# A change to a kernel

A Trainium2 kernel in raw Bass for eight cores. Each change is traced through the code before it is run; then its result is given, and at the end why.

## The inputs

From the reference program:

~~~python
D_MODEL = 1024
BATCH = 4
SEQ = 4096
DEPTH = 1
CHUNK = 64
HEAD_DIM = 64
FOX_HEADS = 8
FOX_WIDTH = FOX_HEADS * HEAD_DIM
SGU_GROUPS = 8
SGU_GROUP_DIM = 64
SGU_WIDTH = SGU_GROUPS * SGU_GROUP_DIM
SGU_LEN = 128
Q_BLOCK = 128
N_BRANCH = 2
D_FF = 4 * D_MODEL
IN_COLS = 3 * FOX_WIDTH + FOX_HEADS + 2 * SGU_WIDTH + N_BRANCH * D_MODEL
EPS = 1e-6
kernel_name = "hybrid_fox_gmlp_gated_block"
def setup_inputs(seed: int = 0) -> dict:
    key = jax.random.key(seed)
    ks = jax.random.split(key, 16)
    f32 = jnp.float32
    nrm = lambda k, shape, fan_in: jax.random.normal(k, shape, f32) * (fan_in ** -0.5)
    return {
        "x": jax.random.normal(ks[0], (BATCH, SEQ, D_MODEL), f32),
        "norm1_g": 1.0 + 0.02 * jax.random.normal(ks[1], (DEPTH, D_MODEL), f32),
        "w_in": nrm(ks[2], (DEPTH, D_MODEL, IN_COLS), D_MODEL),
        "b_f": jax.random.uniform(ks[3], (DEPTH, FOX_HEADS), f32, 1.0, 3.0),
        "ln_v_g": 1.0 + 0.02 * jax.random.normal(ks[4], (DEPTH, SGU_WIDTH), f32),
        "ln_v_b": 0.02 * jax.random.normal(ks[5], (DEPTH, SGU_WIDTH), f32),
        "w_sgu": nrm(ks[6], (DEPTH, SGU_GROUPS, SGU_LEN, SGU_LEN), SGU_LEN),
        "b_sgu": 1.0 + 0.1 * jax.random.normal(ks[7], (DEPTH, SGU_GROUPS, SGU_LEN), f32),
        "w_a": nrm(ks[8], (DEPTH, FOX_WIDTH, D_MODEL), FOX_WIDTH),
        "w_b": nrm(ks[9], (DEPTH, SGU_WIDTH, D_MODEL), SGU_WIDTH),
        "w_o": nrm(ks[10], (DEPTH, D_MODEL, D_MODEL), D_MODEL),
        "norm2_g": 1.0 + 0.02 * jax.random.normal(ks[11], (DEPTH, D_MODEL), f32),
        "w_up": nrm(ks[12], (DEPTH, D_MODEL, D_FF), D_MODEL),
        "w_down": nrm(ks[13], (DEPTH, D_FF, D_MODEL), D_FF),
        "normf_g": 1.0 + 0.02 * jax.random.normal(ks[14], (D_MODEL,), f32),
    }
~~~

## The kernel

This version passes the check below. Parts that the changes do not touch are left out, as marked.

~~~python
import contextlib
from collections import deque
import numpy as np
import concourse.bass as bass
import concourse.mybir as mybir
from concourse.bass_utils import run_bass_kernel_spmd
F32 = mybir.dt.float32
BF16 = mybir.dt.bfloat16
AF = mybir.ActivationFunctionType
ALU = mybir.AluOpType
D = 1024
T = 2048
NH = 8
# ... lines 14 to 37 left out
class Sched:
# ... lines 39 to 82 left out
    def emit(self, stack):
# ... lines 84 to 86 left out
        for e in self.ENGS:
            c = 0
            for o in self.ops[e]:
                if o.dma:
                    b = o.sem
                    if id(b) not in bufsems:
                        bufsems[id(b)] = stack.enter_context(nc.semaphore("d_" + b.name))
# ... lines 94 to 123 left out
KB = 1024
OFF_P = 0
OFF_T = 9 * KB
OFF_W = 19 * KB
OFF_HO = 43 * KB
OFF_VP = 75 * KB
# ... lines 130 to 132 left out
OFF_PT = 147 * KB + 512
# ... lines 134 to 138 left out
OFF_AS = 205 * KB + 512
OFF_MG = OFF_KP
# ... lines 141 to 145 left out
def build():
    nc = bass.Bass("TRN2", target_bir_lowering=False)
    dt_in = lambda n, s: nc.dram_tensor(n, s, F32, kind="ExternalInput").ap()
# ... lines 149 to 152 left out
    wmrg_d = dt_in("wmrg", [8, 128, 24 * 128])
# ... lines 154 to 165 left out
    qind_d = dt_in("qind", [NIND, T])
    out_d = nc.dram_tensor("out", [4, 128, 8 * 512], F32, kind="ExternalOutput").ap()
    scrt_d = nc.dram_tensor("scrt", [4, 128, 4096], BF16, kind="Internal").ap()
    scrk_d = nc.dram_tensor("scrk", [NH * NAUG, 4096], BF16, kind="Internal").ap()
    scrq_d = nc.dram_tensor("scrq", [NH * NAUG, T], BF16, kind="Internal").ap()
    st = contextlib.ExitStack()
    with st:
# ... lines 173 to 177 left out
        def reg(name, segs, parts=(0, 128)):
            assert name not in Bn, name
            b = Buf(name)
            for n2, (segs2, parts2) in ext.items():
                if parts[0] < parts2[1] and parts2[0] < parts[1]:
                    if any(o1 < o2 + l2 and o2 < o1 + l1 for o1, l1 in segs for o2, l2 in segs2):
                        b.alias.append(Bn[n2])
                        Bn[n2].alias.append(b)
# ... lines 186 to 188 left out
        def B(name):
            return Bn[name]
        def at(name, cols, dt, off, bufs=True, parts=(0, 128)):
            nb = cols * (4 if dt == F32 else 2)
            assert off + nb <= ARENA, name
            t = nc.alloc_sbuf_tensor_at(name, [128, cols], dt, offset=base + off)
            if bufs:
                reg(name, [(off, nb)], parts)
            return t
        pcur = [OFF_P]
        def palloc(name, cols, dt):
# ... lines 200 to 202 left out
            assert pcur[0] <= OFF_T
# ... lines 204 to 211 left out
        lng = palloc("lng", 512, F32)
        wsTb = palloc("wsTb", 8 * 128, BF16)
# ... lines 214 to 223 left out
        rstd = [at("rstd%d" % i, 512, F32, OFF_T + 2 * KB * i) for i in range(2)]
        yst = [at("yst%d" % i, 512, BF16, OFF_T + (4 + i) * KB) for i in range(2)]
        spt_all = at("spt_all", 256, F32, OFF_T + 6 * KB, False)
        for i in range(8):
            reg("spt%d" % i, [(OFF_T + 6 * KB + 128 * i, 128)])
        sm = OFF_T + 7 * KB
# ... lines 230 to 241 left out
        WV, WK, WQ = [at(n, 4096, BF16, OFF_W + 8 * KB * i) for i, n in enumerate(("WV", "WK", "WQ"))]
        hown = at("hown", 8 * T, BF16, OFF_HO, False)
        hprev = at("hprev", 8 * 512, BF16, OFF_HP, False)
        for kc in range(8):
            for I in range(4):
                reg("ho%d_%d" % (kc, I), [(OFF_HO + (kc * T + I * 512) * 2, 1024)])
            reg("hp%d" % kc, [(OFF_HP + kc * 1024, 1024)])
        VP = at("VP", 32 * 516, BF16, OFF_VP, False)
        reg("VPo", [(OFF_VP, 32 * 516 * 2)])
        for b_ in range(32):
            reg("VP%d" % b_, [(OFF_VP + b_ * 1032, 1032)])
        QT = at("QT", 4 * T, BF16, OFF_QT, False)
        for p in range(4):
            for I in range(4):
                reg("QT%d_%d" % (p, I), [(OFF_QT + (p * T + I * 512) * 2, 1024)])
                reg("ya%d_%d" % (p, I), [(OFF_QT + (p * T + I * 512) * 2, 1024)])
        yaT = QT
        KpT = [at("KpT%d" % i, 4096, BF16, OFF_KP + 8 * KB * i, False) for i in range(2)]
        QpT = [at("QpT%d" % i, T, BF16, OFF_QP + 4 * KB * i, False) for i in range(2)]
# ... lines 261 to 265 left out
        PT = [at("PT%d" % i, 1024, BF16, OFF_PT + 2 * KB * i) for i in range(3)]
        xbuf = [at("xbuf%d" % i, 8 * 512, F32, OFF_X0 + 16 * KB * i, False) for i in range(2)]
        for i in range(2):
            for hf in range(4):
                reg("xb%d%d" % (i, hf), [(OFF_X0 + 16 * KB * i + 4 * KB * hf, 4 * KB)])
        sq = at("sq", 8 * 512, BF16, OFF_SQ, False)
        for kc in range(8):
            reg("sq%d" % kc, [(OFF_SQ + KB * kc, KB)])
        kst = [at("kst%d" % i, 512, BF16, OFF_KS + KB * i) for i in range(4)]
        astg = [at("astg%d" % i, 512, BF16, OFF_AS + KB * i) for i in range(2)]
        WU, WSV = [at(n, 4096, BF16, OFF_W + 8 * KB * i) for i, n in enumerate(("WU", "WSV"))]
# ... lines 277 to 289 stand in the diff
        mergedT = at("mergedT", 8 * T, BF16, OFF_MG, False)
# ... lines 291 to 298 stand in the diff
            for I in range(4):
                reg("x1_%d_%d" % (dc, I), [(OFF_HO + (dc * T + I * 512) * 4, 2048)])
        h2T = at("h2T", 8 * T, BF16, OFF_H2, False)
        for kc in range(8):
            for I in range(4):
                reg("h2_%d_%d" % (kc, I), [(OFF_H2 + (kc * T + I * 512) * 2, 1024)])
        sq2 = at("sq2", 8 * 512, BF16, OFF_QT, False)
        for kc in range(8):
            reg("sq2_%d" % kc, [(OFF_QT + kc * 1024, 1024)])
        fup = [at("fup0", 4096, BF16, OFF_QT + 8 * KB), at("fup1", 4096, BF16, OFF_W)]
# ... lines 309 to 311 left out
        for i in range(2):
            for fc in range(4):
                reg("aT%d_%d" % (i, fc), [(OFF_MG + 4 * KB * i + fc * 1024, 1024)])
                reg("rl%d_%d" % (i, fc), [(OFF_MG + 8 * KB + 8 * KB * i + fc * 2048, 2048)])
        rs2 = at("rs2", 512, F32, OFF_T)
        ostg = [at("ostg%d" % i, 512, F32, OFF_T + 2 * KB * (i + 1)) for i in range(4)]
        pss = nc.alloc_psum_tensor("pss", [128, 8 * 512], F32)
        def ps(b, n=1):
            return pss[:, b * 512:(b + n) * 512]
        PB = []
# ... lines 322 to 324 left out
        for n_ in ["scrk%d" % i for i in range(8)] + ["scrq%d" % i for i in range(4)] + ["scrt%d_%d" % (p, i) for p in range(4) for i in range(8)]:
            Bn[n_] = Buf(n_)
        def mm(out, lhsT, rhs, start, stop, r, w):
            S.op("pe", lambda e, a=(out, lhsT, rhs, start, stop): e.matmul(a[0], a[1], a[2], start=a[3], stop=a[4]), r, w)
        def act(out, in_, func, r, w, scale=1.0, bias=None):
            if bias is None:
                S.op("act", lambda e, a=(out, in_, func, scale): e.activation(out=a[0], in_=a[1], func=a[2], scale=a[3]), r, w)
            else:
                S.op("act", lambda e, a=(out, in_, func, scale, bias): e.activation(out=a[0], in_=a[1], func=a[2], scale=a[3], bias=a[4]), r, w)
        def acopy(out, in_, r, w):
            S.op("act", lambda e, a=(out, in_): e.copy(a[0], a[1]), r, w)
        def tt(eng, out, in0, in1, op, r, w):
            S.op(eng, lambda e, a=(out, in0, in1, op): e.tensor_tensor(a[0], a[1], a[2], a[3]), r, w)
# ... lines 338 to 344 left out
        def memset(eng, ap, v, w, r=()):
            S.op(eng, lambda e, a=(ap, v): e.memset(a[0], a[1]), r, w)
        def ld(eng, out, in_, wbuf, r=()):
            S.dma(eng, lambda e, a=(out, in_): e.dma_start(out=a[0], in_=a[1]), r, [wbuf], wbuf)
        order = []
        for I in range(4):
            order += [(1, I), (0, I)]
        def xload(pos, eng="pool"):
            own, I = order[pos]
            src = xown_d if own else xprev_d
            i_ = pos % 2
            for hf in range(4):
                bf = B("xb%d%d" % (i_, hf))
                S.dma(eng, lambda e, a=(xbuf[i_][:, hf * 1024:(hf + 1) * 1024], src[I, :, hf * 1024:(hf + 1) * 1024]): e.dma_start(out=a[0], in_=a[1]),
                      [], [bf], bf if eng == "pool" else Buf("xs%d" % hf))
        memset("dve", epsT[:], EPS, [B("epsT")])
        ld("act", gains[:], gains_d[:, :], B("gains"))
        ld("act", bfb[:], bf_d[0:1, :].broadcast_to([128, 32]), B("bfb"))
        xload(0, "sp")
        ld("pool", onesb[:], cst_d[:, 256:384], B("onesb"))
        ld("pool", wf[:], wf_d[:, :], B("wf"))
        ld("pool", WV[:], wproj_d[0], B("WV"), [B("xb03")])
        xload(1)
        ld("pool", WK[:], wproj_d[1], B("WK"))
        ld("pool", WQ[:], wproj_d[2], B("WQ"))
        ld("sp", bexp[0:32, :], bexp_d[:, 0:32], B("bexp"))
        ld("sp", trif[:], cst_d[:, 128:256], B("trif"), [B("xb13")])
        ld("sp", onesf[:], cst_d[:, 256:384], B("onesf"))
        ld("pool", identb[:], cst_d[:, 0:128], B("identb"))
        ld("pool", trimaskb[:], cst_d[:, 384:512], B("trimaskb"))
        for kb in range(2):
            ld("pool", KpT[kb][64 + NAUG:KROWS, :], kind_d[:, :], B("Ki%d" % kb))
            ld("pool", QpT[kb][64 + NAUG:KROWS, :], qind_d[:, :], B("Qi%d" % kb))
        VP4 = VP[:, :].rearrange("p (b q c) -> p b q c", q=4, c=129)
        memset("dve", VP4[:, :, :, 64], 1.0, [B("VPo")])
# ... lines 380 to 386 left out
        def hsl(pos, kc, c0, n):
            own, I = order[pos]
            if own:
                return hown[:, kc * T + I * 512 + c0:kc * T + I * 512 + c0 + n]
            return hprev[:, kc * 512 + c0:kc * 512 + c0 + n]
        def hbuf(pos, kc):
            own, I = order[pos]
            return B("ho%d_%d" % (kc, I)) if own else B("hp%d" % kc)
# ... lines 395 to 402 left out
        def later(n, fn):
            late.append([n, fn])
# ... lines 405 to 407 left out
        def sq_q(pos):
            i_ = pos % 2
            def mk(kc):
                return (0.0, lambda: act(sq[:, kc * 512:(kc + 1) * 512], xbuf[i_][:, kc * 512:(kc + 1) * 512], AF.Square,
                                         [B("xb%d%d" % (i_, kc // 2))], [B("sq%d" % kc)]))
            return [mk(kc) for kc in range(8)]
        rdone, fdone = set(), set()
        def rms_q(pos):
            i_ = pos % 2
            c = {}
            def q(j):
                if j == 0:
                    c["b"] = fbank()
                pb = c["b"]
                for kc in range(4 * j, 4 * j + 4):
                    mm(ps(pb), onesb[:], sq[:, kc * 512:(kc + 1) * 512], kc == 0, kc == 7, [B("sq%d" % kc), B("onesb")], [PB[pb]])
                if j == 1:
                    def fin():
                        act(rstd[i_][:], ps(pb), AF.Ln, [PB[pb], B("epsT")], [B("rstd%d" % i_)], scale=1.0 / 1024.0, bias=epsT[:, 0:1])
                        act(rstd[i_][:], rstd[i_][:], AF.Exp, [B("rstd%d" % i_)], [B("rstd%d" % i_)], scale=-0.5)
                        rdone.add(pos)
                    later(1, fin)
            return [(4 * PASS, lambda: q(0)), (4 * PASS, lambda: q(1))]
        def stt_q(pos):
            i_ = pos % 2
            def mk(kc):
                return (0.0, lambda: stt_1(pos, kc))
            return [mk(kc) for kc in range(8)]
# ... lines 436 to 451 left out
        def v_q(pos, blk):
            own, I = order[pos]
            gb = (4 * own + I) * 4 + blk
            def mms(pv, kc):
                mm(ps(pv), hsl(pos, kc, blk * 128, 128), WV[:, kc * 512:(kc + 1) * 512], kc == 0, kc == 7, [hbuf(pos, kc), B("WV")], [PB[pv]])
            def evict(pv):
                pv4 = ps(pv).rearrange("p (q e d) -> p q e d", e=2, d=64)
                cp("dve", VP4[:, gb, :, 0:64], pv4[:, :, 0, :], [PB[pv]], [B("VP%d" % gb)])
                cp("dve", VP4[:, gb, :, 65:129], pv4[:, :, 1, :], [PB[pv]], [B("VP%d" % gb)])
            return unit_q(mms, evict)
        def f_q(pos):
            own, I = order[pos]
            ci = 4 * own + I
            def q():
                pb = fbank()
                for blk in range(4):
                    for kc in range(8):
                        mm(pss[:, pb * 512 + blk * 8:pb * 512 + blk * 8 + 8], hsl(pos, kc, blk * 128, 128), wf[:, kc * 8:(kc + 1) * 8],
                           kc == 0, kc == 7, [hbuf(pos, kc), B("wf")], [PB[pb]])
                tt("dve", zt[:], pss[:, pb * 512:pb * 512 + 32], bfb[:], ALU.add, [PB[pb], B("bfb")], [B("zt")])
                def fin():
                    act(et[:], zt[:], AF.Exp, [B("zt")], [B("et")], scale=-1.0)
                    act(spt_all[:, ci * 32:(ci + 1) * 32], et[:], AF.Ln, [B("et")], [B("spt%d" % ci)], bias=1.0)
                    fdone.add(pos)
                later(2, fin)
            return [(0.85, q)]
        ksn = [0]
        def kq_q(pos, p, isq):
            own, I = order[pos]
            ci = 4 * own + I
            wt, wn = (WQ, "WQ") if isq else (WK, "WK")
            def mms(pb, kc):
                mm(ps(pb), wt[:, kc * 512 + p * 128:kc * 512 + (p + 1) * 128], hsl(pos, kc, 0, 512), kc == 0, kc == 7, [hbuf(pos, kc), B(wn)], [PB[pb]])
            def evict(pb):
                if isq:
                    cp("dve", QT[:, p * T + I * 512:p * T + (I + 1) * 512], ps(pb), [PB[pb]], [B("QT%d_%d" % (p, I))])
                else:
                    ki = ksn[0] % 4
                    ksn[0] += 1
                    cp("dve", kst[ki][:], ps(pb), [PB[pb]], [B("kst%d" % ki)])
                    S.dma("sp", lambda e, a=(scrt_d[p, :, ci * 512:(ci + 1) * 512], kst[ki][:]): e.dma_start(out=a[0], in_=a[1]),
                          [B("kst%d" % ki)], [B("scrt%d_%d" % (p, ci))], B("kst%d" % ki))
            return unit_q(mms, evict)
# ... lines 495 to 499 left out
        def fin_tot(c):
            def q():
# ... lines 502 to 504 left out
                for h in range(8):
                    mm(pss[0:32, pb * 512 + h:pb * 512 + h + 1], sp3[:, :, h], onesf[:, 0:1], True, True, SPA + [B("onesf")], [PB[pb]])
                cp("dve", totT[0:32, :], pss[0:32, pb * 512:pb * 512 + 8], [PB[pb]], [B("totT")])
                t_b = totT[0:32, :].unsqueeze(1).broadcast_to([32, 4, 8])
                for o in range(2):
                    b0 = 16 * o + 4 * c
                    tt("dve", xfin[0:32, o * 32:(o + 1) * 32].rearrange("p (b h) -> p b h", h=8),
                       bexp[0:32, b0:b0 + 4].unsqueeze(2).broadcast_to([32, 4, 8]), t_b, ALU.mult, [B("bexp"), B("totT")], [B("xfin")])
            return [(0.5, q)]
        def fin_cum(c):
            def q():
                pb = fbank()
                o = pss[:, pb * 512:pb * 512 + 64]
                mm(o, trif[:], spo[:, :, c * 32:(c + 1) * 32], True, False, [B("trif"), B("spt%d" % c), B("spt%d" % (4 + c))], [PB[pb]])
                mm(o, onesf[0:32, :], xfin[0:32, :], False, True, [B("onesf"), B("xfin")], [PB[pb]])
                cp("dve", hia[:], o, [PB[pb]], [B("hia")])
                tt("dve", r1a[:], o, hia[:], ALU.subtract, [PB[pb], B("hia")], [B("r1a")])
                cp("dve", loa[:], r1a[:], [B("r1a")], [B("loa")])
                tt("dve", r2a[:], r1a[:], loa[:], ALU.subtract, [B("r1a"), B("loa")], [B("r2a")])
                cp("dve", lo2a[:], r2a[:], [B("r2a")], [B("lo2a")])
                for j, (tb, tn) in enumerate(((hia, "hia"), (loa, "loa"), (lo2a, "lo2a"))):
                    v = tb[:, :].rearrange("p (b h) -> p b h", h=8)
                    cp("dve", AK4[:, :, :, 3 + j], v, [B(tn)], [B("AK")])
                    ts("dve", AQ4[:, :, :, j], v[:, 4:8, :], -8.0, None, ALU.mult, ALU.bypass, [B(tn)], [B("AQ")])
            return [(0.5, q)]
        ac = [0]
        def fin_tr(c, kind):
            def q():
# ... lines 533 to 536 left out
                for b4 in range(4):
                    mm(pss[0:48, pb * 512 + b4 * 128:pb * 512 + (b4 + 1) * 128], src[:, (b0 + b4) * 48:(b0 + b4 + 1) * 48], identb[:], True, True,
# ... lines 539 to 547 left out
        def headload(n):
            I, h = divmod(n, NH)
            kb, p, r0 = n % 2, h // 2, 64 * (h % 2)
            w = 512 * (I + 1)
            o2 = lambda ap: ap.rearrange("p (o t) -> p o t", o=2)[:, :, 0:w]
            cs = [o * 4 + i for o in range(2) for i in range(I + 1)]
            qs = slice(I * 512, (I + 1) * 512)
            ld("sp", o2(KpT[kb][0:64, :]), o2(scrt_d[p, r0:r0 + 64, :]), B("Kd%d" % kb), [B("scrt%d_%d" % (p, ci)) for ci in cs])
            ld("sp", QpT[kb][0:64, qs], QT[r0:r0 + 64, p * T + I * 512:p * T + (I + 1) * 512], B("Qd%d" % kb), [B("QT%d_%d" % (p, I))])
            ld("sp", o2(KpT[kb][64:64 + NAUG, :]), o2(scrk_d[h * NAUG:(h + 1) * NAUG, :]), B("Ka%d" % kb), [B("scrk%d" % ci) for ci in cs])
            ld("sp", QpT[kb][64:64 + NAUG, qs], scrq_d[h * NAUG:(h + 1) * NAUG, qs], B("Qa%d" % kb), [B("scrq%d" % I)])
        def lg_q(dc, I, j):
            li = (dc * 4 + I) * 2 + j
            wg = Wg[dc % 2]
            def mms(pb, kc):
                mm(ps(pb), wg[:, j * 1024 + kc * 128:j * 1024 + (kc + 1) * 128], hown[:, kc * T + I * 512:kc * T + (I + 1) * 512], kc == 0, kc == 7,
                   [B("Wg%d" % (dc % 2)), B("ho%d_%d" % (kc, I))], [PB[pb]])
            def evict(pb):
                cp("dve", lg[li][:], ps(pb), [PB[pb]], [B("lg%d" % li)])
            return unit_q(mms, evict)
        def gload(dc):
            ld("pool", Wg[dc % 2][:], wmrg_d[dc][:, 1024:3072], B("Wg%d" % (dc % 2)))
        def sv_q(b):
            I, q_ = divmod(b, 4)
            def mms(pb, kc):
                mm(ps(pb), hown[:, kc * T + b * 128:kc * T + (b + 1) * 128], WSV[:, kc * 512:(kc + 1) * 512], kc == 0, kc == 7,
                   [B("ho%d_%d" % (kc, I)), B("WSV")], [PB[pb]])
            def evict(pb):
                gt, gB = g32[b % 4], B("g32%d" % (b % 4))
                s6, s6B, b4 = st6[b % 2], B("st6%d" % (b % 2)), b % 4
                act(gt[:], ps(pb), AF.Gelu, [PB[pb]], [gB])
                S.op("dve", lambda e, a=(s6[:, 0:6], gt[:]): e.bn_stats(a[0], a[1]), [gB], [s6B])
                S.op("dve", lambda e, a=(mv[b4][:, 0:2], s6[:, 0:6]): e.bn_aggr(a[0], a[1]), [s6B], [B("mv%d" % b4)])
                ts("dve", tv[b4][:], mv[b4][:, 1:2], EPS, None, ALU.add, ALU.bypass, [B("mv%d" % b4)], [B("tv%d" % b4)])
# ... lines 582 to 590 stand in the diff
            I, cc = divmod(n, 4)
            def mms(pb, kc):
                mm(ps(pb), WU[:, kc * 512 + cc * 128:kc * 512 + (cc + 1) * 128], hown[:, kc * T + I * 512:kc * T + (I + 1) * 512],
                   kc == 0, kc == 7, [B("WU"), B("ho%d_%d" % (kc, I))], [PB[pb]])
            def evict(pb):
                act(uT[:, cc * T + I * 512:cc * T + (I + 1) * 512], ps(pb), AF.Gelu, [PB[pb]], [B("uT%d_%d" % (I, q_)) for q_ in range(4)])
            return unit_q(mms, evict)
        def mix_q(b):
            def q():
                while b not in vdone:
# ... lines 601 to 607 stand in the diff
                       wsTb[:, g * 128:(g + 1) * 128], True, True, [vB, B("wsTb")], [PB[pb]])
                tt("dve", stmp[i2][:], ps(pb), bsT[:], ALU.add, [PB[pb], B("bsT")], [B("stmp%d" % i2)])
                uv = uT[:, :].rearrange("p (c t) -> p c t", t=T)[:, :, b * 128:(b + 1) * 128]
                uB = B("uT%d_%d" % (b // 4, b % 4))
                tt("dve", uv, stmp[i2][:, :].rearrange("p (c t) -> p c t", t=128), uv, ALU.mult, [B("stmp%d" % i2), uB], [uB])
            return [(0.6, q)]
        def bias2():
            pb = fbank()
            for g in range(8):
                pr, gp = g // 2, g % 2
                mm(pss[gp * 64:(gp + 1) * 64, pb * 512 + pr * 128:pb * 512 + (pr + 1) * 128], onesb[:, 0:64], wsTb[:, g * 128:(g + 1) * 128], True, True,
                   [B("onesb"), B("wsTb")], [PB[pb]])
            for pr in range(4):
# ... lines 621 to 627 stand in the diff
                out.append(q)
                out += pieces[:per]
                pieces = pieces[per:]
            return out + pieces
        def step_fill(it):
            if it[0] > 0.0 and late:
                for l_ in late:
                    l_[0] -= 1
                rest = []
                while late:
                    l_ = late.popleft()
                    if l_[0] <= 0:
                        l_[1]()
                    else:
                        rest.append(l_)
                late.extend(rest)
            it[1]()
            return it[0]
        def run(qs):
            for it in qs:
                step_fill(it)
        def ev(fn):
# ... lines 650 to 656 stand in the diff
        run(sq_q(0) + rms_q(0))
        flush_late()
        run(stt_q(0))
        xload(2)
        run(v_q(0, 0) + v_q(0, 1) + sq_q(1) + v_q(0, 2) + v_q(0, 3) + f_q(0))
        run(rms_q(1))
        flush_late()
        run(stt_q(1))
        xload(3)
        run(v_q(1, 0) + f_q(1) + v_q(1, 1) + v_q(1, 2) + fin_tot(0) + v_q(1, 3))
# ... lines 667 to 705 stand in the diff
                qs += weave(t1, sq_q(o + 2), 2)
                qs += rms_q(o + 2)
                qs += weave(t2, stt_q(o + 2), 2)
# ... lines 709 to 715 stand in the diff
                    qs += ev(lambda: xload(e + 4))
            else:
                qs += t1 + t2 + [("pair", (c, 2))]
# ... lines 719 to 725 stand in the diff
                for I in range(4):
                    for j in range(2):
                        qs += lg_q(dc, I, j)
# ... lines 729 to 734 stand in the diff
        for c in range(1, 4):
            fill.extend(chunk_list(c))
            if c == 1:
                fill.extend(ev(small_loads))
            fill.append(("win", c))
        fill.extend(lg_list())
        fill.append(("win", 4))
        done = set()
        def pop_fill():
            it = fill.popleft()
            if isinstance(it[0], str):
                done.add(it)
                return 0.0
            return step_fill(it)
        def ensure(marker):
            while marker not in done:
                pop_fill()
        def slab(blk, h):
            b0 = blk * 516 + (h // 2) * 129 + 64 * (h % 2)
            return VP[:, b0:b0 + 65]
        steps = []
        for n in range(4 * NH):
            I = n // NH
# ... lines 758 to 763 left out
            for gi, g in enumerate(gl):
                steps.append((n, g, gi, gi == len(gl) - 1, 2 if gi < len(gl) - 1 else 1))
        G = len(steps)
        def emit_S(k):
            n, g, gi, last, nb = steps[k]
            I = n // NH
            if gi == 0:
                if n % NH == 0 and I > 0:
                    ensure(("ready", I))
            kb = n % 2
            for j, q0, bi, co, dg in g:
                pb = 2 * (k % 2) + bi
                w = 512 - q0
                mm(pss[:, pb * 512 + co:pb * 512 + co + w], KpT[kb][0:KROWS, j * 128:(j + 1) * 128],
                   QpT[kb][0:KROWS, I * 512 + q0:(I + 1) * 512], True, not dg,
                   [B(n_ + "%d" % kb) for n_ in ("Kd", "Ka", "Ki", "Qd", "Qa", "Qi")], [PB[pb]])
                if dg:
                    mm(pss[:, pb * 512 + co:pb * 512 + co + 128], identb[:], trimaskb[:], False, True,
                       [B("identb"), B("trimaskb")], [PB[pb]])
        def emit_E(k):
            n, g, gi, last, nb = steps[k]
            sb = 2 * (k % 2)
            act(PT[k % 3][:, 0:512 * nb], ps(sb, nb), AF.Exp, [PB[sb + i] for i in range(nb)], [B("PT%d" % (k % 3))], scale=0.125)
        pend = []
        def emit_PV(k):
            n, g, gi, last, nb = steps[k]
            I, h = divmod(n, NH)
            yb = 4
            first = gi == 0
            tot = [(s_, qb) for s_ in g for qb in range(s_[1] // 128, 4)]
# ... lines 794 to 800 stand in the diff
                y3 = pss[:, yb * 512:yb * 512 + 260].rearrange("p (q c) -> p q c", c=65)
                dc_, d0 = (0, 1) if e else (64, 0)
                S.op("dve", lambda e_, a=(rec[ri][:, :], y3[:, :, dc_]): e_.reciprocal(a[0], a[1]), [PB[yb]], [B("rec%d" % ri)])
                tt("dve", yst[yi][:, :].rearrange("p (q c) -> p q c", c=128)[:, :, 64 * e:64 * e + 64], y3[:, :, d0:d0 + 64],
                   rec[ri][:, :].unsqueeze(2).broadcast_to([128, 4, 64]), ALU.mult, [PB[yb], B("rec%d" % ri)], [B("yst%d" % yi)])
                if e:
                    def tr():
                        p = h // 2
                        tb = fbank()
                        for qb in range(4):
                            mm(pss[:, tb * 512 + qb * 128:tb * 512 + (qb + 1) * 128], yst[yi][:, qb * 128:(qb + 1) * 128], identb[:], True, True,
                               [B("yst%d" % yi), B("identb")], [PB[tb]])
                        cp("dve", yaT[:, p * T + I * 512:p * T + (I + 1) * 512], ps(tb), [PB[tb]], [B("ya%d_%d" % (p, I))])
                    pend.append((k + 2, tr))
        wsum = [0.0] * 4
        for s_ in steps:
            wsum[s_[0] // NH] += 0.94 if s_[4] == 2 else 0.52
        cost_w, cur, wi = [0.0] * 4, 0.0, 0
        for it in fill:
            if it[0] == "win":
                cost_w[wi] = cur
                wi += 1
                cur = 0.0
            elif not isinstance(it[0], str):
                cur += it[0]
        frac = [1.0, 1.0, 1.0, 0.93]
        emit_S(0)
        emit_S(1)
        acc = 0.0
        for k in range(G):
# ... lines 831 to 843 stand in the diff
            if I < 3 and fill and fill[0] == ("win", I + 1):
# ... lines 845 to 850 stand in the diff
                p_[1]()
            if k + 1 < G and steps[k + 1][0] // NH != I:
                ensure(("win", I + 1))
                acc = 0.0
                if I == 2:
                    gload(0)
                    gload(1)
        while fill:
            pop_fill()
        flush_late()
        while pend:
# ... lines 862 to 912 stand in the diff
            ld("pool", fup[s][:], wup_d[e8], B("fup%d" % s))
            ld("pool", fdn[s][:], wdn_d[e8], B("fdn%d" % s))
        def xsl(kc, I):
            return x1T[:, kc * T + I * 512:kc * T + (I + 1) * 512]
        def normA(I):
            for kc in range(8):
                act(sq2[:, kc * 512:(kc + 1) * 512], xsl(kc, I), AF.Square, [B("x1_%d_%d" % (kc, I))], [B("sq2_%d" % kc)], scale=1.0 / 32.0)
        def normB_pieces(I, gfn, dst_fn, dstB_fn, post=None):
            def pre():
                for kc in range(8):
                    mm(ps(7), onesb[:], sq2[:, kc * 512:(kc + 1) * 512], kc == 0, kc == 7, [B("sq2_%d" % kc), B("onesb")], [PB[7]])
                act(rs2[:], ps(7), AF.Ln, [PB[7], B("epsT")], [B("rs2")], bias=epsT[:, 0:1])
                act(rs2[:], rs2[:], AF.Exp, [B("rs2")], [B("rs2")], scale=-0.5)
            def mk(kc):
                def piece():
                    stt(dst_fn(kc), xsl(kc, I), gfn(kc), rs2[:], ALU.mult, ALU.mult, [B("x1_%d_%d" % (kc, I)), B("rs2"), B("gains")], [dstB_fn(kc)])
# ... lines 929 to 932 left out
        def rms2_pieces(I):
            return normB_pieces(I, g2, lambda kc: h2T[:, kc * T + I * 512:kc * T + (I + 1) * 512], lambda kc: B("h2_%d_%d" % (kc, I)))
        ffn_load(0)
        k = 0
        for I in range(4):
            pcs = rms2_pieces(I - 1) if I >= 1 else []
            for dc in range(8):
# ... lines 940 to 942 left out
                ld("sp", xr[:], xown_d[I, :, dc * 512:(dc + 1) * 512], xrB)
                for kc in range(8):
                    mm(ps(pb), Wo[:, kc * 1024 + dc * 128:kc * 1024 + (dc + 1) * 128], mergedT[:, kc * T + I * 512:kc * T + (I + 1) * 512],
                       kc == 0, kc == 7, [B("Wo%d" % (kc // 4)), B("mg%d_%d" % (kc, I))], [PB[pb]])
                tt("dve", xsl(dc, I), ps(pb), xr[:], ALU.add, [PB[pb], xrB], [B("x1_%d_%d" % (dc, I))])
# ... lines 948 to 953 left out
        def ffn_up(n):
            e8, I = divmod(n, 4)
            s = e8 % 2
            a2 = n % 2
            for fc in range(4):
                for kc in range(8):
                    mm(ps(fc), fup[s][:, kc * 512 + fc * 128:kc * 512 + (fc + 1) * 128], h2T[:, kc * T + I * 512:kc * T + (I + 1) * 512],
                       kc == 0, kc == 7, [B("fup%d" % s), B("h2_%d_%d" % (kc, I))], [PB[fc]])
                act(rl[a2][:, fc * 512:(fc + 1) * 512], ps(fc), AF.Relu, [PB[fc]], [B("rl%d_%d" % (a2, fc))])
                tt("pool", aT[a2][:, fc * 512:(fc + 1) * 512], rl[a2][:, fc * 512:(fc + 1) * 512], rl[a2][:, fc * 512:(fc + 1) * 512], ALU.mult,
                   [B("rl%d_%d" % (a2, fc))], [B("aT%d_%d" % (a2, fc))])
        def ffn_down(n, mid=None):
            mid = list(mid) if mid else []
            e8, I = divmod(n, 4)
            s = e8 % 2
            a2 = n % 2
            for dc in range(8):
                pb = 4 + dc % 4
                for fc in range(4):
                    mm(ps(pb), fdn[s][:, fc * 1024 + dc * 128:fc * 1024 + (dc + 1) * 128], aT[a2][:, fc * 512:(fc + 1) * 512],
                       fc == 0, fc == 3, [B("fdn%d" % s), B("aT%d_%d" % (a2, fc))], [PB[pb]])
                tt("dve", xsl(dc, I), ps(pb), xsl(dc, I), ALU.add, [PB[pb], B("x1_%d_%d" % (dc, I))], [B("x1_%d_%d" % (dc, I))])
# ... lines 976 to 1016 left out
def make_in_maps(x, norm1_g, w_in, b_f, ln_v_g, ln_v_b, w_sgu, b_sgu, w_a, w_b, w_o, norm2_g, w_up, w_down, normf_g):
# ... lines 1018 to 1020 left out
    g3 = np.concatenate([f(norm1_g)[0].reshape(8, 128).T, f(norm2_g)[0].reshape(8, 128).T, f(normf_g).reshape(8, 128).T], axis=1)
# ... lines 1022 to 1027 left out
    common = {
# ... lines 1029 to 1032 left out
        "gains": f(g3), "lnbT": f(f(ln_v_b)[0].reshape(4, 128).T), "b_f": f(np.tile(f(b_f).reshape(1, 8), (1, 4))), "lnv": f(ln_v_g).reshape(1, 512),
# ... lines 1034 to 1047 left out
        before = (glob[:, None] < glob[None, :]).astype(np.float32)
# ... lines 1049 to 1071 left out
~~~

## The check

Each version is built for the chip and then run in the instruction-level simulator with its race detector on. The run must end, and the outputs must be finite and agree with the reference within bounds. A version can fail by a data race, a semaphore race, a deadlock, NaN or inf, wrong values, a read of memory that it has not written, or a refusal by the build. The simulator fills memory that was never written with NaN and refuses most reads of bytes that still belong to an earlier tile.

## Change 1, to the kernel above

~~~diff
--- before.py
+++ after.py
@@ -277,13 +277,14 @@
         lg = [at("lg%d" % i, 512, F32, OFF_X0 + 2 * KB * i if i < 20 else OFF_W + (16 + 2 * (i - 20)) * KB) for i in range(24)]
         Wg = [at("Wg%d" % i, 16 * 128, BF16, OFF_HP + 4 * KB * i) for i in range(2)]
         g32 = [at("g32%d" % i, 512, F32, OFF_VP + (16 + 2 * i) * KB) for i in range(4)]
-        vln = [at("vln%d" % i, 512, BF16, OFF_VP + (24 + i) * KB) for i in range(4)]
-        stmp = [at("stmp%d" % i, 512, F32, OFF_VP + (28 + 2 * i) * KB) for i in range(2)]
+        vln = [at("vln%d" % i, 512, BF16, OFF_T + (6 + i) * KB) for i in range(4)]
+        stmp = [at("stmp0", 512, F32, OFF_AS)]
         uT = at("uT", 4 * T, BF16, OFF_VP, False)
         for I in range(4):
             for q_ in range(4):
                 reg("uT%d_%d" % (I, q_), [(OFF_VP + (c * T + I * 512 + q_ * 128) * 2, 256) for c in range(4)])
         Wb = [at("Wb%d" % i, 24 * 128, BF16, OFF_HP + 6 * KB * i) for i in range(2)]
+        Ws = [at("Ws%d" % i, 1024, BF16, OFF_T + 2 * KB * i) for i in range(3)]
         Wo = at("Wo", 8192, BF16, OFF_W, False)
         for i in range(2):
             reg("Wo%d" % i, [(OFF_W + 8 * KB * i, 8 * KB)])
@@ -291,8 +292,7 @@
         for dc in range(8):
             for I in range(4):
                 reg("mg%d_%d" % (dc, I), [(OFF_MG + (dc * T + I * 512) * 2, 1024)])
-        sig = [[at("sig%d%d" % (i, j), 512, F32, OFF_VP + (16 + 4 * i + 2 * j) * KB) for j in range(2)] for i in range(2)]
-        m1 = [[at("m1%d%d" % (i, j), 512, F32, OFF_VP + (24 + 4 * i + 2 * j) * KB) for j in range(2)] for i in range(2)]
+        sig = [[at("sig%d%d" % (i, j), 512, F32, OFF_VP + (16 + (8 + 4 * i + 2 * j) % 16) * KB) for j in range(2)] for i in range(4)]
         xres = [at("xres%d" % i, 512, F32, OFF_XR + 2 * KB * i if i < 3 else OFF_T + 2 * KB * (i - 2)) for i in range(7)]
         x1T = at("x1T", 8 * T, F32, OFF_HO, False)
         for dc in range(8):
@@ -582,9 +582,9 @@
                 tt("pool", rsv[b4][:], tv[b4][:], mhalf[:], ALU.pow, [B("tv%d" % b4), B("mhalf")], [B("rsv%d" % b4)])
                 def nrm():
                     ts("dve", gt[:], gt[:], mv[b4][:, 0:1], rsv[b4][:, 0:1], ALU.subtract, ALU.mult, [gB, B("mv%d" % b4), B("rsv%d" % b4)], [gB])
-                    tt("dve", vln[b4][:], gt[:], lng[:], ALU.mult, [gB, B("lng")], [B("vln%d" % b4)])
+                    tt("pool", vln[b4][:], gt[:], lng[:], ALU.mult, [gB, B("lng")], [B("vln%d" % b4)])
                     vdone.add(b)
-                later(2, nrm)
+                later(4, nrm)
             return unit_q(mms, evict)
         vdone = set()
         def u_q(n):
@@ -601,7 +601,7 @@
                     late.popleft()[1]()
                 pb = fbank()
                 vl, vB = vln[b % 4], B("vln%d" % (b % 4))
-                i2 = b % 2
+                i2 = 0
                 for g in range(8):
                     pr, gp = g // 2, g % 2
                     mm(pss[gp * 64:(gp + 1) * 64, pb * 512 + pr * 128:pb * 512 + (pr + 1) * 128], vl[:, g * 64:(g + 1) * 64],
@@ -621,7 +621,11 @@
                 stt(bsT[:, pr * 128:(pr + 1) * 128], pss[:, pb * 512 + pr * 128:pb * 512 + (pr + 1) * 128], lnbT[:, pr:pr + 1], bsT[:, pr * 128:(pr + 1) * 128],
                     ALU.mult, ALU.add, [PB[pb], B("lnbT"), B("bsT")], [B("bsT")])
         def bundle(dc):
-            ld("pool", Wb[dc % 2][:], wmrg_d[dc], B("Wb%d" % (dc % 2)))
+            if dc < NLG:
+                ld("pool", Ws[dc][:], wmrg_d[dc][:, 0:1024], B("Ws%d" % dc))
+            else:
+                ld("pool", Wb[dc % 2][:], wmrg_d[dc], B("Wb%d" % (dc % 2)))
+        NLG = 3
         def weave(qs, pieces, per):
             out, pieces = [], list(pieces)
             for q in qs:
@@ -650,7 +654,6 @@
             return [(0.0, fn)]
         def small_loads():
             ld("pool", wsTb[:], wsT_d[:, :], B("wsTb"))
-            memset("dve", wsTb[64:128, :].rearrange("p (g i) -> p g i", i=128)[:, :, 0:64], 0.0, [B("wsTb")], [B("wsTb")])
             ld("sp", lng[:], lnv_d[0:1, :].broadcast_to([128, 512]), B("lng"))
             ld("sp", lnbT[:], lnbT_d[:, :], B("lnbT"))
             ld("sp", bsT[:], bsgu_d[:, :], B("bsT"))
@@ -667,39 +670,36 @@
         run(kq_q(0, 0, False) + fin_cum(0) + kq_q(1, 0, False) + kq_q(0, 1, False) + fin_tr(0, 0) + kq_q(0, 2, False) + fin_tr(0, 1) + fin_tr(0, 2))
         run(kq_q(0, 0, True))
         headload(0)
-        run(kq_q(0, 3, False) + kq_q(1, 1, False) + kq_q(1, 2, False) + kq_q(1, 3, False))
         headload(1)
-        run(weave(kq_q(0, 1, True) + kq_q(0, 2, True) + kq_q(0, 3, True), sq_q(2), 2))
+        run(weave(kq_q(0, 3, False) + kq_q(1, 1, False) + kq_q(1, 2, False) + kq_q(1, 3, False), sq_q(2), 1))
+        run(kq_q(0, 1, True) + rms_q(2))
+        run(weave(kq_q(0, 2, True) + kq_q(0, 3, True), stt_q(2), 2))
+        xload(4)
         flush_late()
         ring[:] = [5, 6, 7]
         def chunk_list(c):
             o, e = 2 * c, 2 * c + 1
             qs = []
             if c == 1:
-                qs += rms_q(o)
-                qs += weave(rms_q(o)[:0], [], 1)
-                qs += stt_q(o) + ev(lambda: xload(o + 2)) + sq_q(e)
-                qs += f_q(o) + kq_q(o, 0, False)
-                qs += rms_q(e)
-                qs += weave(kq_q(o, 0, True) + kq_q(o, 1, False), stt_q(e), 2)
+                qs += weave(kq_q(o, 0, False) + kq_q(o, 0, True), sq_q(e), 2)
+                qs += f_q(o) + rms_q(e)
+                qs += weave(v_q(o, 0) + kq_q(o, 1, False), stt_q(e), 2)
                 qs += ev(lambda: xload(e + 2))
             else:
-                qs += kq_q(o, 0, False)
+                qs += kq_q(o, 0, False) + v_q(o, 0)
             qs += f_q(e)
             qs += kq_q(e, 0, False)
-            qs += v_q(o, 0)
+            qs += v_q(o, 1)
             qs += fin_tot(c)
-            qs += v_q(o, 1)
+            qs += v_q(o, 2)
             qs += fin_cum(c)
-            qs += v_q(o, 2)
             qs += v_q(o, 3)
+            qs += kq_q(o, 1, False) if c > 1 else []
             for kind in range(3):
                 qs += fin_tr(c, kind)
                 qs += v_q(e, kind)
             qs += v_q(e, 3)
             qs += [("ready", c)]
-            if c > 1:
-                qs += kq_q(o, 1, False)
             t1 = kq_q(e, 1, False) + kq_q(o, 1, True) + [("pair", (c, 1))]
             t2 = kq_q(o, 2, False) + kq_q(e, 2, False) + kq_q(o, 2, True)
             if c < 3:
@@ -709,7 +709,7 @@
                 if c < 2:
                     qs += ev(lambda: xload(o + 4))
                 qs += [("pair", (c, 2))]
-                qs += weave(f_q(o + 2) + kq_q(o, 3, False) + kq_q(e, 3, False), sq_q(e + 2), 2)
+                qs += weave(kq_q(o, 3, False) + kq_q(e, 3, False), sq_q(e + 2), 2) + f_q(o + 2)
                 qs += rms_q(e + 2)
                 qs += weave(kq_q(o, 3, True) + [("pair", (c, 3))] + kq_q(o + 2, 0, True), stt_q(e + 2), 2)
                 if c < 2:
@@ -719,7 +719,6 @@
                 qs += kq_q(o, 3, False) + kq_q(e, 3, False) + kq_q(o, 3, True)
                 qs += [("pair", (c, 3))]
             return qs
-        NLG = 3
         def lg_list():
             qs = []
             for dc in range(NLG):
@@ -729,6 +728,7 @@
                 if dc + 2 < NLG:
                     qs += ev(lambda dc=dc: gload(dc + 2))
                 if dc == 0:
+                    qs += ev(lambda: memset("pool", wsTb[64:128, :].rearrange("p (g i) -> p g i", i=128)[:, :, 0:64], 0.0, [B("wsTb")], [B("wsTb")]))
                     qs += ev(lambda: (ld("pool", WU[:], wproj_d[3], B("WU")), ld("pool", WSV[:], wproj_d[4], B("WSV"))))
             return qs
         fill = deque()
@@ -794,7 +794,7 @@
             for i, ((j, q0, bi, co, dg), qb) in enumerate(tot):
                 o0 = bi * 512 + co + qb * 128 - q0
                 mm(pss[:, yb * 512 + qb * 65:yb * 512 + (qb + 1) * 65], PT[k % 3][:, o0:o0 + 128], slab(j, h),
-                   first and i == 0, last and i == len(tot) - 1, [B("VP%d" % j), B("VPo"), B("PT%d" % (k % 3))], [PB[yb]])
+                   first and i == 0, last and i == len(tot) - 1, [B("VP%d" % j), B("PT%d" % (k % 3))], [PB[yb]])
             if last:
                 e = h % 2
                 ri, yi = n % 2, (n // 2) % 2
@@ -831,13 +831,6 @@
             n, g, gi, last, nb = steps[k]
             I, h = divmod(n, NH)
             emit_E(k)
-            if gi == 1 and n >= 1 and n + 1 < 4 * NH:
-                In, hn = divmod(n + 1, NH)
-                if In > 0:
-                    ensure(("ready", In))
-                    if hn >= 2:
-                        ensure(("pair", (In, hn // 2)))
-                headload(n + 1)
             acc += cost_w[I] / wsum[I] / frac[I] * (0.94 if nb == 2 else 0.52)
             while fill and acc > 0.0 and not (fill[0] == ("win", I + 1) and I < 3):
                 acc -= pop_fill()
@@ -845,6 +838,14 @@
                 acc = min(acc, 0.0)
             if k + 2 < G:
                 emit_S(k + 2)
+                n2 = steps[k + 2][0] + 2
+                if steps[k + 2][3] and n2 < 4 * NH:
+                    In, hn = divmod(n2, NH)
+                    if In > 0:
+                        ensure(("ready", In))
+                        if hn >= 2:
+                            ensure(("pair", (In, hn // 2)))
+                    headload(n2)
             emit_PV(k)
             for p_ in [p_ for p_ in pend if p_[0] <= k]:
                 pend.remove(p_)
@@ -862,51 +863,60 @@
             pend.pop(0)[1]()
         ring[:] = [0, 1, 2, 3, 5, 6, 7, 4]
         rk[0] = 0
-        bundle(0)
-        bundle(1)
+        for dc in range(NLG + 2):
+            bundle(dc)
         run(ev(bias2))
         for b in range(16):
             run(sv_q(b) + u_q(b))
             if b >= 3 and b % 4 == 3:
-                run(mix_q(b - 3) + (mix_q(b - 2)))
-            elif b >= 4 and b % 4 == 0:
-                run(mix_q(b - 2))
-            elif b >= 4 and b % 4 == 1:
-                run(mix_q(b - 2))
-        run(mix_q(14) + mix_q(15))
-        k = 0
-        for dc in range(8):
-            wt, wB = Wb[dc % 2], B("Wb%d" % (dc % 2))
-            if dc == 1:
+                run(mix_q(b - 3))
+            elif b >= 4 and b % 4 < 3:
+                run(mix_q(b // 4 * 4 - 3 + b % 4))
+        mk_ = [0]
+        def merge_unit(dc, I):
+            st_ = dc < NLG
+            wt, wB = (Ws[dc], B("Ws%d" % dc)) if st_ else (Wb[dc % 2], B("Wb%d" % (dc % 2)))
+            p0 = 4 * (mk_[0] % 2)
+            k2 = mk_[0] % 4
+            mk_[0] += 1
+            if not st_:
+                for j in range(2):
+                    for kc in range(8):
+                        mm(ps(p0 + 2 + j), wt[:, 1024 + j * 1024 + kc * 128:1024 + j * 1024 + (kc + 1) * 128], hown[:, kc * T + I * 512:kc * T + (I + 1) * 512],
+                           kc == 0, kc == 7, [wB, B("ho%d_%d" % (kc, I))], [PB[p0 + 2 + j]])
+            for kc in range(4):
+                mm(ps(p0), wt[:, kc * 128:(kc + 1) * 128], yaT[:, kc * T + I * 512:kc * T + (I + 1) * 512], kc == 0, kc == 3,
+                   [wB, B("ya%d_%d" % (kc, I))], [PB[p0]])
+            for kc in range(4):
+                mm(ps(p0 + 1), wt[:, 512 + kc * 128:512 + (kc + 1) * 128], uT[:, kc * T + I * 512:kc * T + (I + 1) * 512], kc == 0, kc == 3,
+                   [wB] + [B("uT%d_%d" % (I, q_)) for q_ in range(4)], [PB[p0 + 1]])
+            for j in range(2):
+                li = (dc * 4 + I) * 2 + j
+                if st_:
+                    act(sig[k2][j][:], lg[li][:], AF.Sigmoid, [B("lg%d" % li)], [B("sig%d%d" % (k2, j))])
+                else:
+                    act(sig[k2][j][:], ps(p0 + 2 + j), AF.Sigmoid, [PB[p0 + 2 + j]], [B("sig%d%d" % (k2, j))])
+            for j in range(2):
+                tt("dve", sig[k2][j][:], sig[k2][j][:], ps(p0 + j), ALU.mult, [B("sig%d%d" % (k2, j)), PB[p0 + j]], [B("sig%d%d" % (k2, j))])
+            tt("pool", mergedT[:, dc * T + I * 512:dc * T + (I + 1) * 512], sig[k2][0][:], sig[k2][1][:], ALU.add,
+               [B("sig%d0" % k2), B("sig%d1" % k2)], [B("mg%d_%d" % (dc, I))])
+        merge_unit(0, 0)
+        merge_unit(0, 1)
+        run(mix_q(13) + mix_q(14))
+        merge_unit(0, 2)
+        run(mix_q(15))
+        merge_unit(1, 0)
+        merge_unit(1, 1)
+        merge_unit(1, 2)
+        merge_unit(0, 3)
+        merge_unit(1, 3)
+        for dc in range(2, 8):
+            if dc == 3:
                 for i in range(2):
                     ld("pool", Wo[:, i * 4096:(i + 1) * 4096], wo_d[i], B("Wo%d" % i))
             for I in range(4):
-                p0 = 4 * (k % 2)
-                k2 = k % 2
-                k += 1
-                hs = lambda kc: hown[:, kc * T + I * 512:kc * T + (I + 1) * 512]
-                st_ = dc < NLG
-                for kc in range(0 if st_ else 8):
-                    mm(ps(p0 + 2), wt[:, 1024 + kc * 128:1024 + (kc + 1) * 128], hs(kc), kc == 0, kc == 7, [wB, B("ho%d_%d" % (kc, I))], [PB[p0 + 2]])
-                for kc in range(0 if st_ else 8):
-                    mm(ps(p0 + 3), wt[:, 2048 + kc * 128:2048 + (kc + 1) * 128], hs(kc), kc == 0, kc == 7, [wB, B("ho%d_%d" % (kc, I))], [PB[p0 + 3]])
-                for kc in range(4):
-                    mm(ps(p0 + 1), wt[:, 512 + kc * 128:512 + (kc + 1) * 128], uT[:, kc * T + I * 512:kc * T + (I + 1) * 512], kc == 0, kc == 3,
-                       [wB] + [B("uT%d_%d" % (I, q_)) for q_ in range(4)], [PB[p0 + 1]])
-                for kc in range(4):
-                    mm(ps(p0), wt[:, kc * 128:(kc + 1) * 128], yaT[:, kc * T + I * 512:kc * T + (I + 1) * 512], kc == 0, kc == 3,
-                       [wB, B("ya%d_%d" % (kc, I))], [PB[p0]])
-                for j in range(2):
-                    li = (dc * 4 + I) * 2 + j
-                    if st_:
-                        act(sig[k2][j][:], lg[li][:], AF.Sigmoid, [B("lg%d" % li)], [B("sig%d%d" % (k2, j))])
-                    else:
-                        act(sig[k2][j][:], ps(p0 + 2 + j), AF.Sigmoid, [PB[p0 + 2 + j]], [B("sig%d%d" % (k2, j))])
-                tt("dve", m1[k2][1][:], sig[k2][1][:], ps(p0 + 1), ALU.mult, [B("sig%d1" % k2), PB[p0 + 1]], [B("m1%d1" % k2)])
-                tt("dve", m1[k2][0][:], sig[k2][0][:], ps(p0), ALU.mult, [B("sig%d0" % k2), PB[p0]], [B("m1%d0" % k2)])
-                tt("pool", mergedT[:, dc * T + I * 512:dc * T + (I + 1) * 512], m1[k2][0][:], m1[k2][1][:], ALU.add,
-                   [B("m1%d0" % k2), B("m1%d1" % k2)], [B("mg%d_%d" % (dc, I))])
-            if dc + 2 < 8:
+                merge_unit(dc, I)
+            if dc >= NLG and dc + 2 < 8:
                 bundle(dc + 2)
         def ffn_load(e8):
             s = e8 % 2
~~~

### Trace

1. The hunks in order.
 - `vln` moves to OFF_T+6..10 KB; one `stmp` at OFF_AS; new `Ws0..2` at OFF_T+0..6 KB.
 - `m1` goes, and `sig` gets four pairs in OFF_VP+16..32 KB.
 - The `vln` product moves to Pool; `later(4, nrm)`; `i2 = 0`.
 - `bundle` loads `Ws` for dc<3 and `Wb` otherwise.
 - The `wsTb` memset moves to Pool inside `lg_list`.
 - The chunk 0 prologue and `chunk_list` are reordered.
 - PV drops the `VPo` read.
 - `headload` moves behind `emit_S(k + 2)`.
 - The mix schedule changes, and `merge_unit` replaces the merge loop.

2. Space in the T area. OFF_T is 9 KB and OFF_W 19 KB, so it holds 10 KB. `Ws` takes 0..6 (3 x 2048 bytes), `vln` 6..10 (4 x 1024), disjoint. `rstd` and `yst` lie under `Ws`; their last readers are emitted before `bundle(0)`, after the `pend` flush, and `reg` links overlapping names as aliases. `spt` lies under `vln`, used only in the chunk work. Lines 230 to 241 place small tiles from OFF_T+7 KB and are left out; whether a tile live in the SGU phase sits there cannot be read. `xres3..6` cover OFF_T+2..10 later, after the merge.

3. `stmp0` is 512 fp32 = 2048 bytes at 205.5 KB, exactly the two `astg` tiles, so the arena end does not move. Is one copy enough? Its writer and reader are both DVE adds and multiplies within one `mix_q`, in order, with declared read and write on `stmp0`. Closed by those lists.

4. `sig` offsets: i=0 gives 24, 26; i=1 28, 30; i=2 16, 18; i=3 20, 22 (KB after OFF_VP). `uT` holds 0..16. `g32` holds 16..24. Does a merge overwrite a `g32` tile whose `nrm` is still in `late`? Units (0,0) and (0,1) use 24..32, clear of it. By `mix_q(13)` and `mix_q(14)`, nrm 13 and 14 are forced. Unit (0,2) has k2=2 and writes g32_0 and g32_1; the only possibly pending nrm is 15, on g32_3 at 22. By `mix_q(15)` it is forced, before unit (1,0), k2=3, writes 20 and 22. The placement closes it exactly.

5. Mix order by hand: b=3 gives mix 0; b=4,5,6 give 4-3+0=1, 2, 3; b=7 gives 4; 8,9,10 give 5,6,7; 11 gives 8; 12,13,14 give 9,10,11; 15 gives 12; then 13, 14, 15. Every block appears once. `uT` for mix b needs u_q(4*(b//4)..+3): mix 0 runs after u_q(3), mix 12 after u_q(15). 

6. Four-deep tiles with `later(4, nrm)`: sv_q(5) reuses g32_1, mv_1; mix 1 after b=4 has forced nrm 1. sv_q(7) reuses slot 3; mix 3 after b=6 has forced it. sv_q(4) reuses slot 0 after mix 0. `vln[b%4]` for b=5 is written after mix 1 has been emitted. No stale value arises.

7. The `vln` multiply on Pool reads SBUF `gt` and `lng` and writes SBUF; the Trainium skill's GPSIMD page forbids only PSUM. The final Pool add reads two `sig` tiles in SBUF. The gate multiplies read PSUM on DVE, one PSUM input each, in place at equal element positions.

8. `merge_unit` data. `Ws[dc]` has columns 0:1024 of `wmrg`: 0..511 for ya, 512..1023 for uT, matching both slices. dc<3 takes gates from `lg[(dc*4+I)*2+j]`, at most 23. Otherwise the gates sit at 1024 and 2048, as in the removed lines. `bundle(3)` fills Wb1, `bundle(4)` Wb0; dc=3 then loads 5 into Wb1, dc=4 loads 6 into Wb0, dc=5 loads 7 into Wb1. dc=6 uses Wb0, dc=7 Wb1. Correct. Units for dc 0 and 1: (0,0..3) and (1,0..3) all occur; the loop takes 2..7. I=3 units follow mix 15, I=2 needs blocks 8..11, done. Banks p0 0 or 4 with their neighbours are named in PB lists.

9. Early merged writes: mg0 and mg1 occupy the first 8 KB of OFF_KP, which held `KpT0`, dead after attention and aliased. `Wo` overlays WU and WSV (loaded at dc 3), whose readers are finished in program order; lg20..23 sit at OFF_W+16 KB and above.

10. `wsTb`: loaded in `small_loads`, masked at lg dc==0, first read by `bias2` after fill is drained. The memset declares `wsTb` as read and written, so it waits for the load. Closed.

11. `VPo` removed: who orders the ones column before PV? The DVE memset precedes each DVE copy to `VP%d`, and `reg` aliases the two, so the copy that PV waits on stands behind the memset.

12. `headload`: heads 0 and 1 load before the loop, both pair 0, after kq(0,0), kq(1,0), fin_tr and the Q unit. Head m+2 shares kb with m and is emitted after m's last S group, so the overwrite follows all readers. Could a last group be at index 0 or 1 and be skipped? Head 0 in I=0 needs 1280 columns of previous blocks plus 1280 diagonal columns, more than two 1024-column groups, so its last index is 2 or more. Loads 2..31 all occur. `ensure(("ready", In))` and the pair markers lie ahead of `("win", In)` in `fill`; load 8 fires at head 6's end and ready 1 is reachable. Every dependence points backward in emission order, so no wait cycle forms.

13. Prologue: sq_q(2), rms_q(2), then the first positive-cost Q piece fires the `later(1)` rstd step before stt pieces. xload(4) follows stt_q(2) on xbuf0. In chunk 1, sq_q(3) comes after rms_q(2), stt_q(3) writes hprev after the kq_q(1,·) readers, then xload(5); 6 and 7 follow as before. v_q(o,0..3), kq_q(o,0/1) and f_q(o) each occur once for c=1 and c>1; f_q(o+2) stays ahead of the next list's f_q(e), with rms pieces between to fire its `later(2)` step on `zt`.

14. Weighing. No printed line gives a fault. The riskiest new access is `sig` over `g32` while `nrm` is deferred, closed by `run(mix_q(13) + mix_q(14))` and `run(mix_q(15))`. What remains is the unprinted small-tile layout under `vln`. The forecast is that the version passes.

Verdict before the run: it passes the check (chance of passing: 86 in 100).

### Result

The version passed the check. It also gave the right result on a Trainium2 chip.

## Why change 1 passed

A near version read memory that it had not written, or went out of bounds:

~~~text
RuntimeError: Attempt to read data for sbuf tensor g323_144 (id: 108) accessed memory that's potentially conflicting with
  - sig11_161 (line 194, 
~~~

From that version to this one:

~~~diff
--- before.py
+++ after.py
@@ -293,6 +293,5 @@
             for I in range(4):
                 reg("mg%d_%d" % (dc, I), [(OFF_MG + (dc * T + I * 512) * 2, 1024)])
-        sig = [[at("sig%d%d" % (i, j), 512, F32, OFF_VP + (16 + 4 * i + 2 * j) * KB) for j in range(2)] for i in range(2)]
-        m1 = [[at("m1%d%d" % (i, j), 512, F32, OFF_VP + (24 + 4 * i + 2 * j) * KB) for j in range(2)] for i in range(2)]
+        sig = [[at("sig%d%d" % (i, j), 512, F32, OFF_VP + (16 + (8 + 4 * i + 2 * j) % 16) * KB) for j in range(2)] for i in range(4)]
         xres = [at("xres%d" % i, 512, F32, OFF_XR + 2 * KB * i if i < 3 else OFF_T + 2 * KB * (i - 2)) for i in range(7)]
         x1T = at("x1T", 8 * T, F32, OFF_HO, False)
@@ -879,5 +878,5 @@
             wt, wB = (Ws[dc], B("Ws%d" % dc)) if st_ else (Wb[dc % 2], B("Wb%d" % (dc % 2)))
             p0 = 4 * (mk_[0] % 2)
-            k2 = mk_[0] % 2
+            k2 = mk_[0] % 4
             mk_[0] += 1
             if not st_:
@@ -899,7 +898,7 @@
                     act(sig[k2][j][:], ps(p0 + 2 + j), AF.Sigmoid, [PB[p0 + 2 + j]], [B("sig%d%d" % (k2, j))])
             for j in range(2):
-                tt("dve", m1[k2][j][:], sig[k2][j][:], ps(p0 + j), ALU.mult, [B("sig%d%d" % (k2, j)), PB[p0 + j]], [B("m1%d%d" % (k2, j))])
-            tt("pool", mergedT[:, dc * T + I * 512:dc * T + (I + 1) * 512], m1[k2][0][:], m1[k2][1][:], ALU.add,
-               [B("m1%d0" % k2), B("m1%d1" % k2)], [B("mg%d_%d" % (dc, I))])
+                tt("dve", sig[k2][j][:], sig[k2][j][:], ps(p0 + j), ALU.mult, [B("sig%d%d" % (k2, j)), PB[p0 + j]], [B("sig%d%d" % (k2, j))])
+            tt("pool", mergedT[:, dc * T + I * 512:dc * T + (I + 1) * 512], sig[k2][0][:], sig[k2][1][:], ALU.add,
+               [B("sig%d0" % k2), B("sig%d1" % k2)], [B("mg%d_%d" % (dc, I))])
         merge_unit(0, 0)
         merge_unit(0, 1)
~~~

The easiest place to break is the start of the merge. `merge_unit(0, 0)` and `merge_unit(0, 1)` are emitted before `run(mix_q(13) + mix_q(14))`, while `later(4, nrm)` can leave the normalisation of block 15 queued, still due to read `g32[3]` at OFF_VP+22 KB. The sync tracking follows emission order, so a `sig` write emitted first would replace that tile.

The line that keeps it right is the `sig` layout, `(16 + (8 + 4 * i + 2 * j) % 16) * KB`, with `k2 = mk_[0] % 4`. The first two units write 24 to 32 KB, clear of `g32` at 16 to 24. The third, `merge_unit(0, 2)`, writes 16 and 18 (`g32[0]`, `g32[1]`), whose readers are forced by then. The fourth, `merge_unit(1, 0)`, writes 20 and 22 only after `run(mix_q(15))`, and by then `late` has been drained up to block 15.

The near version put `sig` at `16 + 4 * i + 2 * j` with `% 2`, so its second unit wrote `sig11` at 22 KB. The message names exactly this pair: a read of `g323` against `sig11`. That the reader is `nrm` of block 15 is likely, from the code. The older kernel had the same `sig` addresses, but ran `mix_q(14) + mix_q(15)` before any merge. The rule, from the code and the message: a deferred reader must be emitted before its bytes get a new owner.

The trace in hindsight. Step 4 decided it: it worked out all four `sig` pairs and matched each with the `nrm` still pending, which is the overlap the near version hit. Some steps rested on left-out lines: step 2 on the small tiles from OFF_T+7 KB under `vln`, step 11 on the alias handling behind the dropped `VPo`, step 12 on how `gl` groups head 0, and step 13 on the piece costs from `unit_q`. The pass settles the open doubt of step 2, that no live small tile is damaged there in this run, and the chip result agrees.

To carry over. When work that reads a tile is queued with a delay and a later phase is moved ahead of its flush, list the byte range of each early write against the tiles the queued closures still read, and find the call that forces each closure.
